# A change to a kernel

A Trainium2 kernel in Tile. Each change is traced through the code before it is run; then its result is given, and at the end why.

## The inputs

From the reference program:

~~~python
D_MODEL = 2048
BATCH = 1
SEQ = 1024
DEPTH = 1
DEC_BATCH = 1
DEC_SEQ = 512
PAST_LEN = 128
MIX_WIDTH = D_MODEL
HEAD_DIM = 128
ATTN_WIDTH = MIX_WIDTH // 2
N_HEADS = ATTN_WIDTH // HEAD_DIM
N_KV = 2
GROUP = N_HEADS // N_KV
KV_WIDTH = N_KV * HEAD_DIM
WINDOW = 128
BLOCK = 128
ROPE_THETA = 10000.0
GMLP_WIDTH = MIX_WIDTH - ATTN_WIDTH
GMLP_HEAD_DIM = 128
N_GMLP_HEADS = GMLP_WIDTH // GMLP_HEAD_DIM
CHUNK = 128
PLE_DIM = 256
EPS = 1e-6
IN_SPLITS = (
    ATTN_WIDTH,
    ATTN_WIDTH + KV_WIDTH,
    ATTN_WIDTH + 2 * KV_WIDTH,
    2 * ATTN_WIDTH + 2 * KV_WIDTH,
    2 * ATTN_WIDTH + 2 * KV_WIDTH + GMLP_WIDTH,
    2 * ATTN_WIDTH + 2 * KV_WIDTH + 2 * GMLP_WIDTH,
)
IN_WIDTH = 2 * ATTN_WIDTH + 2 * KV_WIDTH + 3 * GMLP_WIDTH
kernel_name = "hymba_window_gqa_gmlp_sandwich_ple_encoder"
_drawn_inputs = setup_inputs
def setup_inputs(seed: int = 0) -> dict:
    key = jax.random.key(seed)
    ks = jax.random.split(key, 16)
    f = jnp.float32
    nrm = jax.random.normal
    return {
        "x_prompt": nrm(ks[0], (BATCH, SEQ, D_MODEL), f),
        "x_sample": nrm(ks[1], (DEC_BATCH, DEC_SEQ, D_MODEL), f),
        "p_prompt": nrm(ks[2], (DEPTH, BATCH, SEQ, PLE_DIM), f),
        "p_sample": nrm(ks[3], (DEPTH, DEC_BATCH, DEC_SEQ, PLE_DIM), f),
        "pre_norm_g": 1.0 + 0.05 * nrm(ks[4], (DEPTH, D_MODEL), f),
        "w_in": nrm(ks[5], (DEPTH, D_MODEL, IN_WIDTH), f) * D_MODEL ** -0.5,
        "attn_sink": 0.5 * nrm(ks[6], (DEPTH, N_HEADS), f),
        "gmlp_ln_g": 1.0 + 0.05 * nrm(ks[7], (DEPTH, GMLP_WIDTH), f),
        "gmlp_ln_b": 0.02 * nrm(ks[8], (DEPTH, GMLP_WIDTH), f),
        "gmlp_ws": nrm(ks[9], (DEPTH, N_GMLP_HEADS, CHUNK, CHUNK), f) * CHUNK ** -0.5,
        "gmlp_bs": 1.0 + 0.05 * nrm(ks[10], (DEPTH, N_GMLP_HEADS, CHUNK), f),
        "w_out": nrm(ks[11], (DEPTH, MIX_WIDTH, D_MODEL), f) * MIX_WIDTH ** -0.5,
        "post_norm_g": 1.0 + 0.05 * nrm(ks[12], (DEPTH, D_MODEL), f),
        "w_pe": nrm(ks[13], (DEPTH, PLE_DIM, D_MODEL), f) * PLE_DIM ** -0.5,
        "w_pg": nrm(ks[14], (DEPTH, D_MODEL, D_MODEL), f) * D_MODEL ** -0.5,
    }
def setup_inputs(seed=0):
    import zlib
    import numpy as np
    out = dict(_drawn_inputs(seed))
    spreads = {}
    factors = {'attn_sink': 8.0, 'gmlp_ln_b': 6.411}
    for name, (base, spread) in spreads.items():
        noise = np.random.default_rng([zlib.crc32(name.encode()), seed]).standard_normal(out[name].shape)
        drawn = base * np.exp(spread * noise) if base else spread * noise
        out[name] = __import__('jax').numpy.asarray(drawn.astype(out[name].dtype))
    for name, factor in factors.items():
        out[name] = (out[name] * factor).astype(out[name].dtype)
    return out
~~~

## The kernel

This version passes the check below. Lines that stand in the diff are not repeated here, as marked.

~~~python
# ... lines 1 to 3 stand in the diff
from concourse import mybir
from concourse.masks import make_identity
from concourse._compat import with_exitstack
F32 = mybir.dt.float32
F32R = mybir.dt.float32r
AF = mybir.ActivationFunctionType
ALU = mybir.AluOpType
P = 128
D = 2048
KT = D // P
T = 512
NQ = T // P
# ... lines 16 to 37 stand in the diff
        return psum.tile([P, T], F32, tag="ps", name=name)
    ident = const.tile([P, P], F32, tag="ident", name="ident")
    make_identity(nc, ident)
    ones = const.tile([P, P], F32, tag="ones", name="ones")
    nc.vector.memset(ones, 1.0)
    nhalf = const.tile([P, NQ], F32, tag="nhalf", name="nhalf")
    nc.vector.memset(nhalf, -0.5)
    pre_sb = const.tile([P, KT], F32, tag="pre", name="pre_sb")
    nc.sync.dma_start(out=pre_sb, in_=pre_g)
    late = {}
    def load_late():
        for name, src, shape in (("post", post_g, [P, KT]), ("sink", sink, [P, NH]),
                                 ("mask", mask, [P, 3 * P]), ("ws", wsT, [P, NH * P]),
                                 ("bs", bs, [P, NH * P])):
            t = const.tile(shape, F32, tag=name, name=f"{name}_sb")
            s = src if name not in ("sink", "bs") else src.partition_broadcast(P)
            nc.sync.dma_start(out=t, in_=s)
            late[name] = t
# ... lines 56 to 327 stand in the diff
                t = work(f"{nm}{r}_{hf}")
                nc.sync.dma_start(out=t, in_=src[:, hf * T:(hf + 1) * T].partition_broadcast(P))
# ... lines 330 to 432 stand in the diff
def _columns(w):
    n = w.shape[1] // P
    return w.reshape(KT, P, n, P).transpose(2, 1, 0, 3).reshape(n, P, KT * P)
def _groups(w):
    n = w.shape[1] // T
    return w.reshape(4, 4, P, n, T).transpose(3, 0, 2, 1, 4).reshape(4 * n, P, 4 * T)
def kernel(**inputs):
    import numpy as np
    import concourse.bacc as _bacc
    from concourse.bass_utils import run_bass_kernel_spmd as _run
    a = {k: np.asarray(v) for k, v in inputs.items()}
    xT = np.ascontiguousarray(np.concatenate([a["x_prompt"][0], a["x_sample"][0]], 0).T)
    pT = np.ascontiguousarray(np.concatenate([a["p_prompt"][0, 0], a["p_sample"][0, 0]], 0).T)
# ... lines 446 to 457 stand in the diff
    wall = np.ascontiguousarray(np.concatenate(parts, 0))
    e = np.arange(0, P, 2, dtype=np.float32) / np.float32(P)
    inv = (np.float32(1.0) / (10000.0 ** e.astype(np.float64)).astype(np.float32)).astype(np.float32)
    ang = (np.arange(1024, dtype=np.float32)[None, :] * inv[:, None]).astype(np.float64)
    c, s = np.cos(ang).astype(np.float32), np.sin(ang).astype(np.float32)
    cos = np.ascontiguousarray(np.concatenate([c, c], 0))
    sin = np.ascontiguousarray(np.concatenate([s, -s], 0))
    d = np.arange(P)[:, None] + P - np.arange(3 * P)[None, :]
    mask = np.where(np.abs(d) <= P, 0.0, -1e30).astype(np.float32)
    cn = np.ascontiguousarray
    arrays = {
        "xT": xT, "pT": pT, "wall": wall,
        "pre_g": cn(a["pre_norm_g"][0].reshape(KT, P).T),
        "post_g": cn(a["post_norm_g"][0].reshape(KT, P).T),
        "sink": cn(a["attn_sink"][0].reshape(1, NH)),
        "ln_g": cn(a["gmlp_ln_g"][0].reshape(1, 1024)),
        "ln_b": cn(a["gmlp_ln_b"][0].reshape(1, 1024)),
        "wsT": cn(a["gmlp_ws"][0].transpose(2, 0, 1).reshape(P, NH * P)),
        "bs": cn(a["gmlp_bs"][0].reshape(1, NH * P)),
        "cos": cos, "sin": sin, "mask": mask,
    }
    nc = _bacc.Bacc("TRN2", target_bir_lowering=False, num_devices=1)
    args = [nc.dram_tensor(n, v.shape, F32, kind="ExternalInput").ap() for n, v in arrays.items()]
    args.append(nc.dram_tensor("outT", (D, 3 * T), F32, kind="ExternalOutput").ap())
    with tile.TileContext(nc, schedule_with_timeline_sim=True) as tc:
        tile_encoder_layer(tc, *args)
    r = _run(nc, [arrays], core_ids=[0])
    o = np.asarray(r.results[0]["outT"]).T
    return cn(o[0:1024])[None], cn(o[1024:1536])[None]
~~~

## The check

Each version is built for the chip and then run in the instruction-level simulator with its race detector on. The run must end, and the outputs must be finite and agree with the reference within bounds. A version can fail by a data race, a semaphore race, a deadlock, NaN or inf, wrong values, a read of memory that it has not written, or a refusal by the build. The simulator fills memory that was never written with NaN and refuses most reads of bytes that still belong to an earlier tile. Tile gives a tile its slot at its first write; tiles of one tag take their slots in the order in which the code first writes them, while other ready work may be reordered; a deadlock over slots is found when the kernel is built.

## Change 1, to the kernel above

~~~diff
--- before.py
+++ after.py
@@ -1,3 +1,4 @@
+import heapq
 from contextlib import ExitStack
 import concourse.bass as bass
 import concourse.tile as tile
@@ -16,22 +17,52 @@
 NH = 8
 EPS = 1e-6
 SCALE = float(P) ** -0.5
-NSLOT = 52
+NQUAD = 13
 W_CHUNKS = 78
+class Line:
+    def __init__(self):
+        self.now = 0.0
+        self.jobs = []
+        self.count = 0
+    def spawn(self, gen, after=0.0):
+        self.count += 1
+        job = [gen, False]
+        heapq.heappush(self.jobs, (self.now + after, self.count, job))
+        return job
+    def _step(self):
+        due, c, job = heapq.heappop(self.jobs)
+        self.now = max(self.now, due)
+        try:
+            wait = next(job[0])
+            heapq.heappush(self.jobs, (self.now + wait, c, job))
+        except StopIteration:
+            job[1] = True
+    def spend(self, us):
+        self.now += us
+    def run_due(self):
+        while self.jobs and self.jobs[0][0] <= self.now:
+            self._step()
+    def finish(self, job):
+        while not job[1]:
+            self._step()
 @with_exitstack
 def tile_encoder_layer(ctx: ExitStack, tc: tile.TileContext, xT, pT, wall, pre_g, post_g, sink,
                        ln_g, ln_b, wsT, bs, cos, sin, mask, out):
     nc = tc.nc
     const = ctx.enter_context(tc.tile_pool(name="const", bufs=1))
-    rawp = ctx.enter_context(tc.tile_pool(name="rawp", bufs=2))
+    rawp = ctx.enter_context(tc.tile_pool(name="rawp", bufs=3))
     wp = ctx.enter_context(tc.tile_pool(name="wp", bufs=3))
-    slots = ctx.enter_context(tc.tile_pool(name="slots", bufs=NSLOT))
-    wk = ctx.enter_context(tc.tile_pool(name="wk", bufs=6))
-    att = ctx.enter_context(tc.tile_pool(name="att", bufs=3))
-    small = ctx.enter_context(tc.tile_pool(name="small", bufs=3))
+    quads = ctx.enter_context(tc.tile_pool(name="quads", bufs=NQUAD))
+    wk = ctx.enter_context(tc.tile_pool(name="wk", bufs=5))
+    att = ctx.enter_context(tc.tile_pool(name="att", bufs=2))
+    small = ctx.enter_context(tc.tile_pool(name="small", bufs=2))
     psum = ctx.enter_context(tc.tile_pool(name="psum", bufs=8, space=bass.MemoryType.PSUM))
-    def slot(name, dt=F32):
-        return slots.tile([P, T], dt, tag="slot", name=name)
+    ctx.enter_context(tc.manual_schedule(engines={mybir.EngineType.PE}))
+    line = Line()
+    def quad(name, dt=F32):
+        return quads.tile([P, 4, T], dt, tag="quad", name=name)
+    def pair(name):
+        return quad(f"{name}h", F32R), quad(f"{name}l", F32R)
     def work(name, dt=F32):
         return wk.tile([P, T], dt, tag="wk", name=name)
     def bank(name):
@@ -56,272 +87,329 @@
         t = const.tile([P, NH], F32, tag="nsink", name="nsink_sb")
         nc.vector.tensor_scalar(out=t, in0=late["sink"], scalar1=-1.0, scalar2=None, op0=ALU.mult)
         late["nsink"] = t
-    kT = {p: const.tile([P, 2, 640], F32R, tag=f"kT{p}", name=f"kT_{p}") for p in ("hi", "lo")}
-    v_sb = const.tile([P, 5, 256], F32, tag="v", name="v_sb")
+    kT = [const.tile([P, 2, 640], F32R, tag=f"kT{p}", name=f"kT_{p}") for p in "hl"]
+    v_sb = [const.tile([P, 5, 256], F32R, tag=f"v{p}", name=f"v_{p}") for p in "hl"]
     class Stream:
         def __init__(self):
             self.i = 0
             self.ready = []
-        def pull(self):
-            if self.i >= 3 * W_CHUNKS:
+            self.raws = []
+            self.total = 3 * W_CHUNKS * 2
+            self.loaded = 0
+        def load(self):
+            if self.loaded < self.total:
+                i = self.loaded
+                raw = rawp.tile([P, 1024], F32, tag="raw", name=f"raw{i}")
+                c, h = (i // 2) % W_CHUNKS, i % 2
+                nc.sync.dma_start(out=raw, in_=wall[c, :, h * 1024:(h + 1) * 1024])
+                self.raws.append(raw)
+                self.loaded += 1
+        def split(self):
+            if self.i >= self.total:
                 return
-            raw = rawp.tile([P, 2048], F32, tag="raw", name=f"raw{self.i}")
-            nc.sync.dma_start(out=raw, in_=wall[self.i % W_CHUNKS])
-            halves = []
-            for h in range(2):
-                s = raw[:, h * 1024:(h + 1) * 1024]
-                hi = wp.tile([P, 1024], F32R, tag="whi", name=f"whi{self.i}_{h}")
-                lo = wp.tile([P, 1024], F32R, tag="wlo", name=f"wlo{self.i}_{h}")
-                nc.scalar.activation(hi, s, AF.Copy)
-                nc.vector.tensor_tensor(out=lo, in0=s, in1=hi.bitcast(F32), op=ALU.subtract)
-                halves.append((hi, lo))
-            self.ready.append(halves)
+            if not self.raws:
+                self.load()
+            raw = self.raws.pop(0)
+            hi = wp.tile([P, 1024], F32R, tag="whi", name=f"whi{self.i}")
+            lo = wp.tile([P, 1024], F32R, tag="wlo", name=f"wlo{self.i}")
+            nc.scalar.activation(hi, raw, AF.Copy)
+            nc.vector.tensor_tensor(out=lo, in0=raw, in1=hi.bitcast(F32), op=ALU.subtract)
+            self.ready.append((hi, lo))
             self.i += 1
+            while len(self.raws) < 2 and self.loaded < self.total:
+                self.load()
         def next(self):
-            while len(self.ready) < 2 and self.i < 3 * W_CHUNKS:
-                self.pull()
+            while len(self.ready) < 2 and self.i < self.total:
+                self.split()
             return self.ready.pop(0)
     stream = Stream()
-    def mm3(ps, l, r, start, stop, **kw):
+    def mm3(ps, l, r, start, stop, us, **kw):
         nc.tensor.matmul(ps, lhsT=l[0], rhs=r[0], start=start, stop=False, **kw)
         nc.tensor.matmul(ps, lhsT=l[0], rhs=r[1], start=False, stop=False, **kw)
         nc.tensor.matmul(ps, lhsT=l[1], rhs=r[0], start=False, stop=stop, **kw)
-    def cut(pair, a, b):
-        return pair[0][:, a:b], pair[1][:, a:b]
-    def split(src, name, alloc=slot):
-        hi, lo = alloc(f"{name}h", F32R), alloc(f"{name}l", F32R)
-        nc.scalar.activation(hi, src, AF.Copy)
-        nc.vector.tensor_tensor(out=lo, in0=src, in1=hi.bitcast(F32), op=ALU.subtract)
-        return hi, lo
+        line.spend(3 * us)
+    def cut(pr, a, b):
+        return pr[0][:, a:b], pr[1][:, a:b]
+    def tile_of(prs, k):
+        pr = prs[k // 4]
+        return pr[0][:, k % 4, :], pr[1][:, k % 4, :]
+    def split_to(src, dst):
+        nc.scalar.activation(dst[0], src, AF.Copy)
+        nc.vector.tensor_tensor(out=dst[1], in0=src, in1=dst[0].bitcast(F32), op=ALU.subtract)
     def column(acts, name):
-        w = stream.next()
         ps = bank(f"ps_{name}")
         for k in range(KT):
+            if k % 8 == 0:
+                w = stream.next()
             a = (k % 8) * P
-            mm3(ps, cut(w[k // 8], a, a + P), acts[k], k == 0, k == KT - 1)
+            mm3(ps, cut(w, a, a + P), tile_of(acts, k), k == 0, k == KT - 1, 0.213)
+            line.run_due()
         return ps
-    def group(acts, name):
+    def group(acts, name, need=None):
         pss = [bank(f"ps_{name}{c}") for c in range(4)]
-        for ch in range(4):
-            w = stream.next()
-            for k in range(ch * 4, ch * 4 + 4):
-                for c in range(4):
-                    a = (k % 2) * 512 + c * P
-                    mm3(pss[c], cut(w[(k % 4) // 2], a, a + P), acts[k], k == 0, k == KT - 1)
+        for k in range(KT):
+            if k % 2 == 0:
+                w = stream.next()
+            if need is not None:
+                need(k)
+            for c in range(4):
+                a = (k % 2) * 512 + c * P
+                mm3(pss[c], cut(w, a, a + P), tile_of(acts, k), k == 0, k == KT - 1, 0.213)
+            line.run_due()
         return pss
     def rstd_of(acc, name, n=NQ):
         ps = bank(f"ps_ss_{name}")
         for t in range(n):
             nc.tensor.matmul(ps[:, t:t + 1], lhsT=acc[:, t * P:(t + 1) * P], rhs=ones[:, 0:1],
                              start=True, stop=True)
-        col = small.tile([P, NQ], F32, tag="rstd", name=f"rstd_{name}")
+        col = small.tile([P, NQ], F32, tag=f"rstd{n}", name=f"rstd_{name}")
         nc.vector.tensor_scalar(out=col[:, 0:n], in0=ps[:, 0:n], scalar1=1.0 / D, scalar2=EPS,
                                 op0=ALU.mult, op1=ALU.add)
         nc.gpsimd.tensor_tensor(out=col[:, 0:n], in0=col[:, 0:n], in1=nhalf[:, 0:n], op=ALU.pow)
         return col
-    def over_partitions(col, name, alloc):
+    def diag_of(col, name):
         dg = work(f"dg_{name}")
         nc.vector.tensor_tensor(out=dg.rearrange("p (t q) -> p t q", t=NQ),
                                 in0=ident.unsqueeze(1).broadcast_to([P, NQ, P]),
                                 in1=col.unsqueeze(2).broadcast_to([P, NQ, P]), op=ALU.mult)
+        return dg
+    def over_partitions(dg, name, b):
         ps = bank(f"ps_b_{name}")
         nc.tensor.matmul(ps, lhsT=ones, rhs=dg, start=True, stop=True)
-        b = alloc(f"rb_{name}")
+        line.spend(0.85)
         nc.scalar.activation(b, ps, AF.Copy)
-        return b
-    rB = {}
-    rcol = {}
-    acc_pool = ctx.enter_context(tc.tile_pool(name="accp", bufs=1))
-    def accum(acc, k, sq, eng):
-        if k == 0:
+    def accum(acc, first, sq, eng):
+        if first:
             eng.tensor_copy(out=acc, in_=sq)
         else:
             eng.tensor_tensor(out=acc, in0=acc, in1=sq, op=ALU.add)
-    def prep_h(r, todo, k0, k1):
-        if k0 == 0:
-            todo["h"] = []
-            todo["acc"] = acc_pool.tile([P, T], F32, tag="acc", name=f"accx{r}")
+    def prep_h(r, st, k0, k1):
         for k in range(k0, k1):
+            if k == 0:
+                st["h"] = []
+                st["acc"] = wk.tile([P, T], F32, tag="acc", name=f"accx{r}", bufs=1)
+            if k % 4 == 0:
+                st["h"].append(pair(f"h{r}_{k // 4}"))
             x = work(f"x{r}_{k}")
             nc.sync.dma_start(out=x, in_=xT[k * P:(k + 1) * P, r * T:(r + 1) * T])
-            hi, lo = slot(f"h{r}_{k}h", F32R), slot(f"h{r}_{k}l", F32R)
+            hi, lo = tile_of(st["h"], k)
             nc.scalar.activation(hi, x, AF.Copy, scale=pre_sb[:, k:k + 1])
             nc.vector.scalar_tensor_tensor(out=lo, in0=x, scalar=pre_sb[:, k:k + 1],
                                            in1=hi.bitcast(F32), op0=ALU.mult, op1=ALU.subtract)
-            todo["h"].append((hi, lo))
-            sq = work(f"sqx{r}_{k}")
-            nc.scalar.activation(sq, x, AF.Square)
-            accum(todo["acc"], k, sq, nc.gpsimd)
-    def prep_extra():
-        hx = []
-        acc = acc_pool.tile([P, P], F32, tag="accx", name="acc_ex", bufs=1)
-        for j in range(4):
-            x = work(f"xe{j}")
-            xv = x.rearrange("p (k t) -> p k t", k=4)
-            nc.sync.dma_start(out=xv, in_=xT[j * 512:(j + 1) * 512, T:T + P]
-                              .rearrange("(k p) t -> p k t", p=P))
-            hi, lo = slot(f"hx{j}h", F32R), slot(f"hx{j}l", F32R)
-            sq = work(f"sqe{j}")
-            nc.scalar.activation(sq, x, AF.Square)
-            for i in range(4):
-                k, s = 4 * j + i, slice(i * P, (i + 1) * P)
-                nc.scalar.activation(hi[:, s], x[:, s], AF.Copy, scale=pre_sb[:, k:k + 1])
-                nc.vector.scalar_tensor_tensor(out=lo[:, s], in0=x[:, s], scalar=pre_sb[:, k:k + 1],
-                                               in1=hi[:, s].bitcast(F32), op0=ALU.mult, op1=ALU.subtract)
-                hx.append((hi[:, s], lo[:, s]))
-                accum(acc, k, sq[:, s], nc.gpsimd)
-        return hx, acc
-    def rope(src, c, s, dsts, name, n):
+            nc.scalar.activation(x, x, AF.Square)
+            accum(st["acc"], k == 0, x, nc.gpsimd)
+    def prep_extra(st, j):
+        if j == 0:
+            st["hx"] = pair("hx")
+            st["accx"] = wk.tile([P, P], F32, tag="accx", name="acc_ex", bufs=1)
+        x = work(f"xe{j}")
+        nc.sync.dma_start(out=x.rearrange("p (k t) -> p k t", k=4),
+                          in_=xT[j * 512:(j + 1) * 512, T:T + P].rearrange("(k p) t -> p k t", p=P))
+        hi, lo = st["hx"][0][:, j, :], st["hx"][1][:, j, :]
+        for i in range(4):
+            k, s = 4 * j + i, slice(i * P, (i + 1) * P)
+            nc.scalar.activation(hi[:, s], x[:, s], AF.Copy, scale=pre_sb[:, k:k + 1])
+            nc.vector.scalar_tensor_tensor(out=lo[:, s], in0=x[:, s], scalar=pre_sb[:, k:k + 1],
+                                           in1=hi[:, s].bitcast(F32), op0=ALU.mult, op1=ALU.subtract)
+        nc.scalar.activation(x, x, AF.Square)
+        for i in range(4):
+            accum(st["accx"], 4 * j + i == 0, x[:, i * P:(i + 1) * P], nc.gpsimd)
+    def rope(src, c, s, dst, name, n):
         a, b = work(f"ra_{name}"), work(f"rb_{name}")
         nc.vector.tensor_tensor(out=a[:, 0:n], in0=src, in1=c, op=ALU.mult)
         nc.vector.tensor_tensor(out=b[0:64, 0:n], in0=src[64:128], in1=s[64:128], op=ALU.mult)
         nc.vector.tensor_tensor(out=b[64:128, 0:n], in0=src[0:64], in1=s[0:64], op=ALU.mult)
-        nc.gpsimd.tensor_tensor(out=a[:, 0:n], in0=a[:, 0:n], in1=b[:, 0:n], op=ALU.add)
-        hi, lo = dsts
-        nc.scalar.activation(hi, a[:, 0:n], AF.Copy)
-        nc.vector.tensor_tensor(out=lo, in0=a[:, 0:n], in1=hi.bitcast(F32), op=ALU.subtract)
-    def block(r, cur, nxt):
+        nc.vector.tensor_tensor(out=a[:, 0:n], in0=a[:, 0:n], in1=b[:, 0:n], op=ALU.add)
+        split_to(a[:, 0:n], dst)
+    def block(r, st, nxt):
         if r == 0:
-            prep_h(0, cur, 0, 1)
-            stream.pull()
-            prep_h(0, cur, 1, KT)
-            hx, acc_ex = prep_extra()
+            for j in range(4):
+                prep_h(0, st, 4 * j, 4 * j + 1)
+                prep_extra(st, j)
+                prep_h(0, st, 4 * j + 1, 4 * j + 4)
         elif r == 1:
-            for p in ("hi", "lo"):
+            for p in range(2):
                 nc.vector.tensor_copy(out=kT[p][:, :, 0:256], in_=kT[p][:, :, 384:640].bitcast(F32))
-            nc.gpsimd.tensor_copy(out=v_sb[:, 0:2, :], in_=v_sb[:, 3:5, :])
-        acts = cur["h"]
+                nc.gpsimd.tensor_copy(out=v_sb[p][:, 0:2, :], in_=v_sb[p][:, 3:5, :].bitcast(F32))
+        h = st["h"]
         t0 = 1 if r == 1 else 0
         nk = T - t0 * P
         ps_k = [bank(f"ps_k{r}_{i}") for i in range(2)]
         ps_v = [bank(f"ps_v{r}_{i}") for i in range(2)]
         ps_x = bank("ps_x") if r == 0 else None
-        for ch in range(4):
-            w = stream.next()
-            for k in range(4 * ch, 4 * ch + 4):
-                a = (k % 2) * 512
-                wt = w[(k % 4) // 2]
-                for i in range(2):
-                    mm3(ps_k[i][:, 0:nk], cut(wt, a + i * P, a + (i + 1) * P),
-                        cut(acts[k], t0 * P, T), k == 0, k == KT - 1)
-                for t in range(t0, NQ):
-                    mm3(ps_v[t // 2][:, (t % 2) * 256:(t % 2) * 256 + 256],
-                        cut(acts[k], t * P, (t + 1) * P), cut(wt, a + 256, a + 512),
-                        k == 0 and (t % 2 == 0 or t == t0), k == KT - 1, skip_group_check=True)
-                if r == 0:
-                    mm3(ps_x, hx[k], cut(wt, a, a + 512), k == 0, k == KT - 1)
+        for k in range(KT):
+            if k % 2 == 0:
+                w = stream.next()
+            a = (k % 2) * 512
+            act = tile_of(h, k)
+            for i in range(2):
+                mm3(ps_k[i][:, 0:nk], cut(w, a + i * P, a + (i + 1) * P), cut(act, t0 * P, T),
+                    k == 0, k == KT - 1, nk / 2400.)
+            for t in range(t0, NQ):
+                mm3(ps_v[t // 2][:, (t % 2) * 256:(t % 2) * 256 + 256],
+                    cut(act, t * P, (t + 1) * P), cut(w, a + 256, a + 512),
+                    k == 0 and (t % 2 == 0 or t == t0), k == KT - 1, 0.109, skip_group_check=True)
+            if r == 0:
+                hx = st["hx"]
+                s = slice((k % 4) * P, (k % 4 + 1) * P)
+                mm3(ps_x, [hx[p][:, k // 4, s] for p in range(2)], cut(w, a, a + 512),
+                    k == 0, k == KT - 1, 0.213)
+            line.run_due()
         if r == 0:
             load_late()
-        rc = rstd_of(cur["acc"], f"pre{r}")
-        rb = over_partitions(rc, f"pre{r}", lambda n: wk.tile([P, T], F32, tag="rb", name=n, bufs=1))
-        pos = T if r == 1 else 0
-        cs = []
-        for nm, src in (("cos", cos), ("sin", sin)):
-            t = wk.tile([P, T], F32, tag=nm, name=f"{nm}{r}", bufs=1)
-            nc.sync.dma_start(out=t, in_=src[:, pos:pos + T])
-            nc.vector.tensor_tensor(out=t, in0=t, in1=rb, op=ALU.mult)
-            cs.append(t)
+        rb = wk.tile([P, T], F32, tag="rb", name=f"rb{r}", bufs=1)
+        cs = [wk.tile([P, T], F32, tag=nm, name=f"{nm}{r}", bufs=1) for nm in ("cos", "sin")]
+        shared = {}
         k0 = 256 if r == 1 else 0
-        for i in range(2):
-            rope(ps_k[i][:, 0:nk], cs[0][:, t0 * P:T], cs[1][:, t0 * P:T],
-                 [kT[p][:, i, k0:k0 + nk] for p in ("hi", "lo")], f"k{r}_{i}", nk)
-        for t in range(t0, NQ):
-            nc.scalar.activation(v_sb[:, t + (1 if r == 1 else 0), :],
-                                 ps_v[t // 2][:, (t % 2) * 256:(t % 2) * 256 + 256], AF.Copy,
-                                 scale=rc[:, t:t + 1])
-        if r == 0:
-            rx = rstd_of(acc_ex, "ex", 1)
-            nc.scalar.activation(v_sb[:, 4, :], ps_x[:, 256:512], AF.Copy, scale=rx[:, 0:1])
-            kx = work("kx")
-            nc.scalar.activation(kx[:, 0:256], ps_x[:, 0:256], AF.Copy, scale=rx[:, 0:1])
-            ps_t = bank("ps_kxt")
+        def finish_kv():
+            yield 3.0
+            rc = shared["rc"] = rstd_of(st["acc"], f"pre{r}")
+            dg = diag_of(rc, f"pre{r}")
+            vs = [(t, t + (1 if r == 1 else 0), ps_v[t // 2][:, (t % 2) * 256:(t % 2) * 256 + 256],
+                   rc[:, t:t + 1]) for t in range(t0, NQ)]
+            if r == 0:
+                rx = rstd_of(st["accx"], "ex", 1)
+                vs.append((4, 4, ps_x[:, 256:512], rx[:, 0:1]))
+            for t, b, src, sc in vs:
+                v = work(f"v{r}_{t}")
+                nc.scalar.activation(v[:, 0:256], src, AF.Copy, scale=sc)
+                split_to(v[:, 0:256], [x[:, b, :] for x in v_sb])
+            yield 4.0
+            over_partitions(dg, f"pre{r}", rb)
+            pos = T if r == 1 else 0
+            for t, src in zip(cs, (cos, sin)):
+                nc.sync.dma_start(out=t, in_=src[:, pos:pos + T])
+                nc.vector.tensor_tensor(out=t, in0=t, in1=rb, op=ALU.mult)
             for i in range(2):
-                nc.tensor.transpose(ps_t[:, i * P:(i + 1) * P], kx[:, i * P:(i + 1) * P], ident)
-            ct = work("cos_ex")
-            nc.sync.dma_start(out=ct[:, 0:P], in_=cos[:, T:T + P])
-            nc.sync.dma_start(out=ct[:, P:2 * P], in_=sin[:, T:T + P])
-            for i in range(2):
-                rope(ps_t[:, i * P:(i + 1) * P], ct[:, 0:P], ct[:, P:2 * P],
-                     [kT[p][:, i, 512:640] for p in ("hi", "lo")], f"kx{i}", P)
-        mix = [None] * KT
+                rope(ps_k[i][:, 0:nk], cs[0][:, t0 * P:T], cs[1][:, t0 * P:T],
+                     [x[:, i, k0:k0 + nk] for x in kT], f"k{r}_{i}", nk)
+            if r == 0:
+                kx = work("kx")
+                nc.scalar.activation(kx[:, 0:256], ps_x[:, 0:256], AF.Copy, scale=rx[:, 0:1])
+                yield 3.0
+                ps_t = bank("ps_kxt")
+                for i in range(2):
+                    nc.tensor.transpose(ps_t[:, i * P:(i + 1) * P], kx[:, i * P:(i + 1) * P], ident)
+                ct = work("cos_ex")
+                nc.sync.dma_start(out=ct[:, 0:P], in_=cos[:, T:T + P])
+                nc.sync.dma_start(out=ct[:, P:2 * P], in_=sin[:, T:T + P])
+                for i in range(2):
+                    rope(ps_t[:, i * P:(i + 1) * P], ct[:, 0:P], ct[:, P:2 * P],
+                         [x[:, i, 512:640] for x in kT], f"kx{i}", P)
+        kv_job = line.spawn(finish_kv())
+        mix = [None] * 4
         qb0 = 1 if r == 1 else 0
         nkb = 4 if r == 2 else 5
-        def attend(i, q, sga):
-            g = i // 4
-            nm = small.tile([P, NQ], F32, tag="nm", name=f"nm{r}_{i}")
-            sm = small.tile([P, NQ], F32, tag="sm", name=f"sm{r}_{i}")
-            es = small.tile([P, NQ], F32, tag="es", name=f"es{r}_{i}")
-            ps_, spans = [], []
-            for n in range(NQ):
-                b0, b1 = max(0, qb0 + n - 1), min(nkb, qb0 + n + 2)
-                m0 = (b0 - (qb0 + n - 1)) * P
-                w = (b1 - b0) * P
-                s = bank(f"ps_s{r}_{i}_{n}")
-                mm3(s[:, 0:w], cut(q, n * P, (n + 1) * P),
-                    [kT[p][:, g, b0 * P:b1 * P] for p in ("hi", "lo")], True, True)
-                p = att.tile([P, 384], F32, tag="p", name=f"p{r}_{i}_{n}", bufs=5)
+        def attend(g, n, q):
+            nm = small.tile([P, 4], F32, tag="nm", name=f"nm{r}_{g}_{n}")
+            sm = small.tile([P, 4], F32, tag="sm", name=f"sm{r}_{g}_{n}")
+            es = small.tile([P, 4], F32, tag="es", name=f"es{r}_{g}_{n}")
+            b0, b1 = max(0, qb0 + n - 1), min(nkb, qb0 + n + 2)
+            m0 = (b0 - (qb0 + n - 1)) * P
+            w = (b1 - b0) * P
+            ps_ = []
+            for i in range(4):
+                hd = 4 * g + i
+                s = bank(f"ps_s{r}_{hd}_{n}")
+                mm3(s[:, 0:w], [x[:, i, n * P:(n + 1) * P] for x in q],
+                    [x[:, g, b0 * P:b1 * P] for x in kT], True, True, w / 2400.)
+                p = att.tile([P, 384], F32, tag="p", name=f"p{r}_{hd}_{n}", bufs=6)
                 nc.vector.tensor_tensor_reduce(out=p[:, 0:w], in0=s[:, 0:w],
                                                in1=late["mask"][:, m0:m0 + w], op0=ALU.add, op1=ALU.min,
-                                               scale=-SCALE, scalar=late["nsink"][:, i:i + 1],
-                                               accum_out=nm[:, n:n + 1])
-                nc.scalar.activation(p[:, 0:w], p[:, 0:w], AF.Exp, scale=-1.0, bias=nm[:, n:n + 1],
-                                     accum_out=sm[:, n:n + 1])
+                                               scale=-SCALE, scalar=late["nsink"][:, hd:hd + 1],
+                                               accum_out=nm[:, i:i + 1])
+                nc.scalar.activation(p[:, 0:w], p[:, 0:w], AF.Exp, scale=-1.0, bias=nm[:, i:i + 1],
+                                     accum_out=sm[:, i:i + 1])
                 ps_.append(p)
-                spans.append((b0, b1))
-            nc.scalar.activation(es, nm, AF.Exp, bias=late["sink"][:, i:i + 1])
+                yield 1.5
+            nc.vector.tensor_tensor(out=es, in0=nm, in1=late["sink"][:, 4 * g:4 * g + 4], op=ALU.add)
+            nc.scalar.activation(es, es, AF.Exp)
             nc.vector.tensor_tensor(out=sm, in0=sm, in1=es, op=ALU.add)
             nc.vector.reciprocal(out=sm, in_=sm)
-            o = bank(f"ps_o{r}_{i}")
+            for i in range(4):
+                nc.vector.tensor_scalar(out=ps_[i][:, 0:w], in0=ps_[i][:, 0:w],
+                                        scalar1=sm[:, i:i + 1], scalar2=None, op0=ALU.mult)
+            yield 5.0
+            pts = []
+            for b in range(b1 - b0):
+                tp = bank(f"ps_t{r}_{g}_{n}_{b}")
+                for i in range(4):
+                    nc.tensor.transpose(tp[:, i * P:(i + 1) * P], ps_[i][:, b * P:(b + 1) * P], ident)
+                line.spend(0.43)
+                pt = [att.tile([P, T], F32R, tag=f"pt{x}", name=f"pt{x}{r}_{g}_{n}_{b}") for x in "hl"]
+                split_to(tp, pt)
+                pts.append(pt)
+                if b < b1 - b0 - 1:
+                    yield 1.0
+            yield 3.0
+            o = bank(f"ps_o{r}_{g}_{n}")
+            for b in range(b0, b1):
+                mm3(o, [x[:, b, g * P:(g + 1) * P] for x in v_sb], pts[b - b0], b == b0, b == b1 - 1, 0.213)
+            a = mix[g][:, :, n * P:(n + 1) * P]
+            nc.vector.tensor_tensor(out=a, in0=o.rearrange("p (i q) -> p i q", i=4), in1=a, op=ALU.mult)
+        jobs = []
+        for g in range(2):
+            sga = mix[g] = quad(f"mixa{r}_{g}")
+            for i in range(4):
+                ps = column(h, f"ga{r}_{4 * g + i}")
+                if g == 0 and i == 0:
+                    line.finish(kv_job)
+                nc.vector.tensor_tensor(out=sga[:, i, :], in0=ps, in1=rb, op=ALU.mult)
+            nc.scalar.activation(sga, sga, AF.Silu)
+            q = pair(f"q{r}_{g}")
+            for i in range(4):
+                ps = column(h, f"q{r}_{4 * g + i}")
+                rope(ps, cs[0], cs[1], [x[:, i, :] for x in q], f"q{r}_{4 * g + i}", T)
             for n in range(NQ):
-                b0, b1 = spans[n]
-                w = (b1 - b0) * P
-                p = ps_[n]
-                nc.vector.tensor_scalar(out=p[:, 0:w], in0=p[:, 0:w], scalar1=sm[:, n:n + 1],
-                                        scalar2=None, op0=ALU.mult)
-                tp = bank(f"ps_t{r}_{i}_{n}")
-                for b in range(b1 - b0):
-                    nc.tensor.transpose(tp[:, b * P:(b + 1) * P], p[:, b * P:(b + 1) * P], ident)
-                pt = att.tile([P, 384], F32, tag="pt", name=f"pt{r}_{i}_{n}")
-                nc.scalar.activation(pt[:, 0:w], tp[:, 0:w], AF.Copy)
-                for b in range(b0, b1):
-                    nc.tensor.matmul(o[:, n * P:(n + 1) * P], lhsT=v_sb[:, b, g * P:(g + 1) * P],
-                                     rhs=pt[:, (b - b0) * P:(b - b0 + 1) * P],
-                                     start=b == b0, stop=b == b1 - 1)
-            nc.vector.tensor_tensor(out=sga, in0=o, in1=sga, op=ALU.mult)
-            mix[i] = sga
-        def gate(ps, name, fn):
-            t = work(f"{name}_t")
-            nc.vector.tensor_tensor(out=t, in0=ps, in1=rb, op=ALU.mult)
-            return t
-        for j in range(NH // 2):
-            gts = []
-            for i in (2 * j, 2 * j + 1):
-                ps = column(acts, f"ga{r}_{i}")
-                t = gate(ps, f"ga{r}_{i}", AF.Silu)
-                gts.append(t)
-            sg = []
-            for i, t in zip((2 * j, 2 * j + 1), gts):
-                s = slot(f"sga{r}_{i}")
-                nc.scalar.activation(s, t, AF.Silu)
-                sg.append(s)
-            for i in (2 * j, 2 * j + 1):
-                ps = column(acts, f"q{r}_{i}")
-                q = [slot(f"q{p}{r}_{i}", F32R) for p in "hl"]
-                rope(ps, cs[0], cs[1], q, f"q{r}_{i}", T)
-                attend(i, q, sg[i - 2 * j])
-        vn = [[None, None] for _ in range(NQ)]
+                jobs.append(line.spawn(attend(g, n, q), 7.0 + 9.0 * n))
+        def up(hf):
+            gu = mix[2 + hf] = quad(f"gu{r}_{hf}")
+            for i in range(4):
+                ps = column(h, f"u{r}_{4 * hf + i}")
+                nc.vector.tensor_tensor(out=gu[:, i, :], in0=ps, in1=rb, op=ALU.mult)
+            nc.scalar.activation(gu, gu, AF.Gelu)
+        def gate(hf):
+            for i in range(4):
+                ps = column(h, f"gg{r}_{4 * hf + i}")
+                t = work(f"gg{r}_{4 * hf + i}")
+                nc.vector.tensor_tensor(out=t, in0=ps, in1=rb, op=ALU.mult)
+                nc.scalar.activation(t, t, AF.Silu)
+                g = mix[2 + hf][:, i, :]
+                nc.gpsimd.tensor_tensor(out=g, in0=g, in1=t, op=ALU.mult)
+        vn = [None, None]
+        def mixing(hf):
+            for i in range(4):
+                hd = 4 * hf + i
+                pm = bank(f"ps_m{r}_{hd}")
+                for t in range(NQ):
+                    nc.tensor.matmul(pm[:, t * P:(t + 1) * P], lhsT=vn[hf][:, t, i * P:(i + 1) * P],
+                                     rhs=late["ws"][:, hd * P:(hd + 1) * P], start=True, stop=True)
+                    line.spend(0.214)
+                m = work(f"m{r}_{hd}")
+                nc.vector.tensor_tensor(out=m.rearrange("p (t q) -> p t q", t=NQ),
+                                        in0=pm.rearrange("p (t q) -> p t q", t=NQ),
+                                        in1=late["bs"][:, hd * P:(hd + 1) * P].unsqueeze(1)
+                                        .broadcast_to([P, NQ, P]), op=ALU.add)
+                g = mix[2 + hf][:, i, :]
+                nc.gpsimd.tensor_tensor(out=g, in0=g, in1=m, op=ALU.mult)
+                yield 2.0
+        up(0)
         for hf in range(2):
             pss = [bank(f"ps_vg{r}_{hf}_{t}") for t in range(NQ)]
-            for ch in range(4):
-                w = stream.next()
-                for k in range(4 * ch, 4 * ch + 4):
-                    a = (k % 2) * 512
-                    for t in range(NQ):
-                        mm3(pss[t], cut(acts[k], t * P, (t + 1) * P),
-                            cut(w[(k % 4) // 2], a, a + 512), k == 0, k == KT - 1)
+            for k in range(KT):
+                if k % 2 == 0:
+                    w = stream.next()
+                a = (k % 2) * 512
+                for t in range(NQ):
+                    mm3(pss[t], cut(tile_of(h, k), t * P, (t + 1) * P), cut(w, a, a + 512),
+                        k == 0, k == KT - 1, 0.213)
+                line.run_due()
+            if hf == 0:
+                for j in jobs:
+                    line.finish(j)
+            vn[hf] = quad(f"vn{r}_{hf}")
             for t in range(NQ):
-                vn[t][hf] = slot(f"vn{r}_{t}_{hf}")
-                nc.scalar.activation(vn[t][hf], pss[t], AF.Gelu, scale=rc[:, t:t + 1])
+                nc.scalar.activation(vn[hf][:, t, :], pss[t], AF.Gelu, scale=shared["rc"][:, t:t + 1])
         lnw = []
         for nm, src in (("lng", ln_g), ("lnb", ln_b)):
             for hf in range(2):
@@ -330,103 +418,96 @@
                 lnw.append(t)
         mv = small.tile([P, NQ, 2], F32, tag="mv", name=f"mv{r}")
         for t in range(NQ):
-            st = small.tile([P, 2, 6], F32, tag="st", name=f"st{r}_{t}")
+            sb = small.tile([P, 2, 6], F32, tag="st", name=f"st{r}_{t}")
             for hf in range(2):
-                nc.vector.bn_stats(out=st[:, hf, :], in_=vn[t][hf])
-            nc.vector.bn_aggr(out=mv[:, t, :], in_=st)
+                nc.vector.bn_stats(out=sb[:, hf, :], in_=vn[hf][:, t, :])
+            nc.vector.bn_aggr(out=mv[:, t, :], in_=sb)
         rv = small.tile([P, NQ], F32, tag="rv", name=f"rv{r}")
         nc.vector.tensor_scalar(out=rv, in0=mv[:, :, 1], scalar1=EPS, scalar2=None, op0=ALU.add)
         nc.gpsimd.tensor_tensor(out=rv, in0=rv, in1=nhalf, op=ALU.pow)
         for hf in range(2):
             for t in range(NQ):
-                z = vn[t][hf]
+                z = vn[hf][:, t, :]
                 nc.vector.tensor_scalar(out=z, in0=z, scalar1=mv[:, t, 0:1], scalar2=rv[:, t:t + 1],
                                         op0=ALU.subtract, op1=ALU.mult)
                 nc.gpsimd.tensor_tensor(out=z, in0=z, in1=lnw[hf], op=ALU.mult)
                 nc.vector.tensor_tensor(out=z, in0=z, in1=lnw[2 + hf], op=ALU.add)
-        for hf in range(2):
-            gu = []
-            for i in range(4 * hf, 4 * hf + 4):
-                ps = column(acts, f"u{r}_{i}")
-                t = slot(f"gu{r}_{i}")
-                nc.vector.tensor_tensor(out=t, in0=ps, in1=rb, op=ALU.mult)
-                gu.append(t)
-            for t in gu:
-                nc.scalar.activation(t, t, AF.Gelu)
-            for i in range(4 * hf, 4 * hf + 4):
-                pm = bank(f"ps_m{r}_{i}")
-                for t in range(NQ):
-                    nc.tensor.matmul(pm[:, t * P:(t + 1) * P],
-                                     lhsT=vn[t][hf][:, (i % 4) * P:(i % 4 + 1) * P],
-                                     rhs=late["ws"][:, i * P:(i + 1) * P], start=True, stop=True)
-                m = work(f"m{r}_{i}")
-                nc.vector.tensor_tensor(out=m.rearrange("p (t q) -> p t q", t=NQ),
-                                        in0=pm.rearrange("p (t q) -> p t q", t=NQ),
-                                        in1=late["bs"][:, i * P:(i + 1) * P].unsqueeze(1)
-                                        .broadcast_to([P, NQ, P]), op=ALU.add)
-                g = gu[i % 4]
-                nc.gpsimd.tensor_tensor(out=g, in0=g, in1=m, op=ALU.mult)
-            for i in range(4 * hf, 4 * hf + 4):
-                ps = column(acts, f"gg{r}_{i}")
-                t = work(f"gg{r}_{i}")
-                nc.vector.tensor_tensor(out=t, in0=ps, in1=rb, op=ALU.mult)
-                nc.scalar.activation(t, t, AF.Silu)
-                nc.vector.tensor_tensor(out=gu[i % 4], in0=gu[i % 4], in1=t, op=ALU.mult)
-                mix[NH + i] = gu[i % 4]
-        mx = [split(mix[k], f"mx{r}_{k}") for k in range(KT)]
+        mj = line.spawn(mixing(0), 24.0)
+        gate(0)
+        line.finish(mj)
+        mj = line.spawn(mixing(1), 12.0)
+        up(1)
+        line.finish(mj)
+        gate(1)
+        mx = []
+        for j in range(4):
+            pr = pair(f"mx{r}_{j}")
+            for i in range(4):
+                split_to(mix[j][:, i, :], [x[:, i, :] for x in pr])
+            mx.append(pr)
         ys = []
-        accy = acc_pool.tile([P, T], F32, tag="acc", name=f"accy{r}")
+        accy = wk.tile([P, T], F32, tag="acc", name=f"accy{r}", bufs=1)
         def leave_y(ps, k):
-            y = slot(f"y{r}_{k}")
-            nc.scalar.activation(y, ps, AF.Copy, scale=late["post"][:, k:k + 1])
+            if k % 4 == 0:
+                ys.append(quad(f"y{r}_{k // 4}"))
+            nc.scalar.activation(ys[k // 4][:, k % 4, :], ps, AF.Copy, scale=late["post"][:, k:k + 1])
             sq = work(f"sqy{r}_{k}")
             nc.scalar.activation(sq, ps, AF.Square)
-            accum(accy, k, sq, nc.gpsimd)
-            ys.append(y)
+            accum(accy, k == 0, sq, nc.vector if k > 12 else nc.gpsimd)
         for k, ps in enumerate(group(mx, f"y{r}_")):
             leave_y(ps, k)
         for k in range(4, KT):
             leave_y(column(mx, f"y{r}_{k}"), k)
-        pp = []
+        pq = quad(f"pp{r}", F32R)
         for k in range(2):
             t = work(f"p{r}_{k}")
             nc.sync.dma_start(out=t, in_=pT[k * P:(k + 1) * P, r * T:(r + 1) * T])
-            pp.append(split(t, f"pp{r}_{k}"))
+            split_to(t, [pq[:, k, :], pq[:, 2 + k, :]])
+        ryb = wk.tile([P, T], F32, tag="rb", name=f"ryb{r}", bufs=1)
+        x2 = []
+        def norm_y():
+            yield 3.0
+            dg = diag_of(rstd_of(accy, f"post{r}"), f"post{r}")
+            yield 4.0
+            over_partitions(dg, f"post{r}", ryb)
+            for k in range(KT):
+                if k % 4 == 0:
+                    x2.append(pair(f"x2{r}_{k // 4}"))
+                x = work(f"xr{r}_{k}")
+                nc.sync.dma_start(out=x, in_=xT[k * P:(k + 1) * P, r * T:(r + 1) * T])
+                y = ys[k // 4][:, k % 4, :]
+                nc.gpsimd.tensor_tensor(out=y, in0=y, in1=ryb, op=ALU.mult)
+                nc.vector.tensor_tensor(out=x, in0=x, in1=y, op=ALU.add)
+                split_to(x, tile_of(x2, k))
+        nj = line.spawn(norm_y())
         pe = []
-        for c in range(2):
-            w = stream.next()
-            for j in range(8):
-                ps = bank(f"ps_pe{r}_{8 * c + j}")
-                for k in range(2):
-                    a = (j % 4) * 256 + k * P
-                    mm3(ps, cut(w[j // 4], a, a + P), pp[k], k == 0, k == 1)
-                t = slot(f"pe{r}_{8 * c + j}")
-                nc.scalar.activation(t, ps, AF.Copy)
-                pe.append(t)
-        ry = rstd_of(accy, f"post{r}")
-        ryb = over_partitions(ry, f"post{r}", work)
-        x2 = []
-        for k in range(KT):
-            x = work(f"xr{r}_{k}")
-            nc.sync.dma_start(out=x, in_=xT[k * P:(k + 1) * P, r * T:(r + 1) * T])
-            nc.gpsimd.tensor_tensor(out=ys[k], in0=ys[k], in1=ryb, op=ALU.mult)
-            nc.vector.tensor_tensor(out=x, in0=x, in1=ys[k], op=ALU.add)
-            x2.append(split(x, f"x2{r}_{k}"))
+        for j in range(16):
+            if j % 4 == 0:
+                w = stream.next()
+                pe.append(quad(f"pe{r}_{j // 4}"))
+            ps = bank(f"ps_pe{r}_{j}")
+            for k in range(2):
+                a = (j % 4) * 256 + k * P
+                mm3(ps, cut(w, a, a + P), [pq[:, k, :], pq[:, 2 + k, :]], k == 0, k == 1, 0.213)
+            line.run_due()
+            nc.scalar.activation(pe[-1][:, j % 4, :], ps, AF.Copy)
+        line.finish(nj)
         def leave(ps, k):
             s = work(f"sg{r}_{k}")
             nc.scalar.activation(s, ps, AF.Sigmoid)
-            nc.vector.tensor_tensor(out=s, in0=s, in1=pe[k], op=ALU.mult)
-            nc.gpsimd.tensor_tensor(out=s, in0=s, in1=x2[k][1].bitcast(F32), op=ALU.add)
-            nc.vector.tensor_tensor(out=s, in0=s, in1=x2[k][0].bitcast(F32), op=ALU.add)
+            nc.vector.tensor_tensor(out=s, in0=s, in1=pe[k // 4][:, k % 4, :], op=ALU.mult)
+            hi, lo = tile_of(x2, k)
+            nc.gpsimd.tensor_tensor(out=s, in0=s, in1=lo.bitcast(F32), op=ALU.add)
+            nc.vector.tensor_tensor(out=s, in0=s, in1=hi.bitcast(F32), op=ALU.add)
             nc.sync.dma_start(out=out[k * P:(k + 1) * P, r * T:(r + 1) * T], in_=s)
         for k, ps in enumerate(group(x2, f"pg{r}_")):
             leave(ps, k)
         for k in range(4, KT):
             leave(column(x2, f"pg{r}_{k}"), k)
-            if nxt is not None and k - 4 < 10:
+            if nxt is not None and k < 12:
                 prep_h(r + 1, nxt, k - 4, k - 3)
         if nxt is not None:
-            prep_h(r + 1, nxt, 10, KT)
+            prep_h(r + 1, nxt, 8, KT)
     state = [{}, {}, {}]
     for r in range(3):
         block(r, state[r], state[r + 1] if r < 2 else None)
@@ -446,12 +527,8 @@
     w_in, w_out, w_pe, w_pg = a["w_in"][0], a["w_out"][0], a["w_pe"][0], a["w_pg"][0]
     q, ga = _columns(w_in[:, 0:1024]), _columns(w_in[:, 1536:2560])
     u, gg = _columns(w_in[:, 2560:3584]), _columns(w_in[:, 4608:5632])
-    parts = [_groups(w_in[:, 1024:1536])]
-    for j in range(4):
-        parts += [ga[2 * j:2 * j + 2], q[2 * j:2 * j + 2]]
-    parts.append(_groups(w_in[:, 3584:4608]))
-    for j in range(2):
-        parts += [u[4 * j:4 * j + 4], gg[4 * j:4 * j + 4]]
+    parts = [_groups(w_in[:, 1024:1536]), ga[0:4], q[0:4], ga[4:8], q[4:8], u[0:4],
+             _groups(w_in[:, 3584:4608]), gg[0:4], u[4:8], gg[4:8]]
     parts += [_groups(w_out[:, 0:512]), _columns(w_out[:, 512:])]
     parts.append(w_pe.reshape(2, P, 2, 8, P).transpose(2, 1, 3, 0, 4).reshape(2, P, 2048))
     parts += [_groups(w_pg[:, 0:512]), _columns(w_pg[:, 512:])]
~~~

### Trace

1. Hunks in order.
 - Header: `heapq`, `NQUAD = 13`, and class `Line`, a host clock that interleaves generators by estimated microseconds.
 - Pools: `rawp` 3, `quads` 13 of [P,4,T], `wk` 5, `att` 2, `small` 2, and `manual_schedule` on PE.
 - Stream: half-chunk `raw`, `whi`, `wlo`. `v_sb` becomes a hi/lo pair, as `kT` already was.
 - `column`/`group`: call `line.run_due()` after each k.
 - Prep, rope, `finish_kv`, `attend`: generators, with PSUM tag `ps`, and tags `p` (6) and `pt` (2).
 - gMLP: `up`, `gate`, `mixing` as functions or generators over `mix[2 + hf]`.
 - Tail: `mx`, `y`, `norm_y`, `pe`, `leave` on quads.
 - Host: weight parts reordered.

2. Space. Quads 13 × 8192 = 106496; raw 12288; whi and wlo 24576; wk 10240; acc, accx, rb, cos, sin 8704; p 9216; pt 8192. Constants: ident and ones 1024, mask 1536, ws and bs 8192, kT 10240, v 10240, small ones about 224, so 31456. `small` is about 576. Total 211744 bytes. The Trainium skill's SBUF page gives about 208 KiB usable, 212992 bytes. About 1.2 KiB is left, so it fits.

3. Weight order. The host gives kv, ga0-3, q0-3, ga4-7, q4-7, u0-3, vg, gg0-3, u4-7, gg4-7. The code consumes kv, then per g four `ga` and four `q`, `up(0)`, two vg groups, `gate(0)`, `up(1)`, `gate(1)`. They agree. A column takes two halves (`k % 8 == 0`), a group eight (`k % 2 == 0`), and pe four (`j % 4 == 0`), which matches 78 × 2 halves per block.

4. Do quads deadlock early? Block 0: h 8, hx 2, mixa0 1, q0 pair 2, total 13. `mixa` for g=1 and q1h take the hx slots after the kv matmuls. q1l needs a q0 tile released. Its first write follows five columns, about 51 µs, while attend jobs start at 7, 16, 25 and 34 and issue their four scores within roughly 6 to 8 µs. The score reads therefore precede it in PE order, and no cycle forms.

5. PSUM at kv: ps_k 2, ps_v 2, ps_x 1, one column and two `ps_ss` make 8. The `ps_b` bank waits for a `ps_ss` bank that `tensor_scalar` frees, and that needs no later PE work. Before the first use of `rb`, `line.finish(kv_job)` runs, so `rb`, `cs` and `shared["rc"]` are written first.

6. `pt` has two slots for up to three blocks. The third pair waits for the first, whose reader is the b0 product in `mm3(o, ...)`. That product is earlier in PE order than the one needing the third pair, and the third transposes need no `pt`. It closes. For `p`, the third score tile of the next job waits on the earlier job's transposes, while PE needs only banks meanwhile.

7. vn0 is written after `line.finish(j)` for every attend job, so the q1 pair is free: h 8, mixa 2, gu0, vn0, vn1 make 13. gu1 needs a release. `line.finish(mj)` after `gate(0)` puts every read of vn0 in program order first, so gu1 takes a freed slot.

8. `mixing(0)` is spawned after `up(0)` has completed, so its reads of `mix[2]` follow the Gelu. Does `mixing(1)` have the same guarantee? The lines are `mj = line.spawn(mixing(1), 12.0)`, then `up(1)`, then `line.finish(mj)`. The spawn comes before `up(1)`, and `column` runs due jobs inside it.

9. Run this by hand with N the clock at the spawn; the earlier jobs are finished. Each k spends 3 × 0.213 = 0.639, so a column is 10.22 µs.
 - `up(1)` sets `mix[3] = quad("gu..1")`. Column u4 ends at N+10.22, then `gu[:, 0, :]` is written by `tensor_tensor(out=gu[:, i, :], in0=ps, in1=rb)`.
 - Column u5: after its third k the clock is N+12.14, at or past N+12. `run_due` steps `mixing(1)` with i=0. It emits four matmuls on vn1 (spends 0.856), `m`, and `nc.gpsimd.tensor_tensor(out=g, in0=g, in1=m, op=ALU.mult)` on `mix[3][:, 0, :]`. Those bytes hold the raw u, since the Gelu is not yet issued.
 - `yield 2.0` makes the next step due near N+15.0. Column u5 ends only near N+21. So i=1 runs inside u5, and the multiply reads `mix[3][:, 1, :]`, for which no write has been issued.
 - i=2 follows near N+18, also inside u5, reading `[:, 2, :]`, and i=3 near N+21, around the end of u5 or start of u6, reading `[:, 3, :]`. Both come before their writers.

10. Can the dependency tracking repair this? Tile orders accesses as traced. The reads of slices 1 to 3 are traced before the writes, so the later DVE writes wait for them, not the other way round. The slot belonged to a tile such as vn0, so those bytes still hold an earlier tile's data in the new tile. Only `[:, 0, :]` was written through gu1.

11. Had the bytes been readable, the numbers would also be wrong. Slice 0 becomes `Gelu(u*m)` where the layer needs `Gelu(u)*m`, because `nc.scalar.activation(gu, gu, AF.Gelu)` is issued after the multiply. Slices 1 to 3 would lose `m` altogether, being overwritten by u·rb. That comes later than the refused read.

12. Remaining places. In `norm_y`, x2 needs 8 quads beside y 4, pq 1 and two pe; y quads are freed as x2 fills, so it advances. Prefetch of h at k=8 has one slot from pe1, and its lo half waits for pe2, freed by `leave` of k=11; the held `x` tiles are at most three of five `wk` slots by then, so `leave(11)` still gets its tile. The four `lnw` tiles occupy `wk` while the z loop needs no other work tile. No other fault appears.

13. Weighing. The early start of `mixing(1)` follows from host arithmetic alone, so it holds on every schedule, in block 0 first. It is met as a read of gu1 slices that nothing has written and that belong to an older tile. Wrong values rank behind it. The forecast is a refused read of unwritten or stale tile data.

Verdict before the run: it reads memory that it has not written, or goes out of bounds (chance of passing: 3 in 100).

### Result

The version read memory that it had not written, or went out of bounds.

~~~text
RuntimeError: Attempt to read data for sbuf tensor gu0_1_3500 (id: 437) accessed memory that's potentially conflicting with
  - vn0_0_2902 (line 63, id: 369)
~~~

## Trying a fix

Steps 8 to 10 found this fault: the message's gu0_1 is `mix[3]` of block 0, filled by `up(1)`, and vn0_0 is the earlier tile on its bytes. A repair must spawn `mixing(1)` after `up(1)`; `gate(1)` can then overlap it, as `gate(0)` does `mixing(0)`.

~~~diff
--- before.py
+++ after.py
@@ -436,8 +436,8 @@
         gate(0)
         line.finish(mj)
+        up(1)
         mj = line.spawn(mixing(1), 12.0)
-        up(1)
+        gate(1)
         line.finish(mj)
-        gate(1)
         mx = []
         for j in range(4):
~~~

All four slices and the Gelu of gu0_1 are now traced before any multiply by `m`. The multiplies by `t` and `m` commute and share one engine. The quad count stays 13: h 8, mix 4, vn1 1, with vn1 read before `mx` begins. The four columns of `gate(1)` share banks and work tiles with `mixing(1)`, as in the first half. A later fault that the refused read hid remains the main risk. Chance of passing: 87 in 100.

The patched version passed the check.

The run confirms that the refused read is gone and that no second fault was hidden behind it; the patched version was not run on a chip. The patch cures the fault: the Gelu is issued before the first multiply by `m`. It gives up the overlap of `mixing(1)` with `up(1)`. The "must" in the try is too strong, since the code shows another place (not run): inside `mixing`, the multiply alone could be held back until `up(1)` has ended.

## Why change 1 failed

The deciding rule comes from the check: most reads of bytes that still belong to an earlier tile are refused, the multiply by `m` here among them, and tracing the write after the read cannot repair it. Before the change no clock placed these lines: each half issued the writes of u·rb, the Gelu, and then the multiply by `m` in straight order.

A chip would be harmed (not run): by the code's order slice 0 becomes Gelu(u·m), and slices 1 to 3 lose m.

The trace in hindsight. Steps 8 to 10 decided it, and step 7 had already foreseen that `gu1` needs the slot that `vn0` gives up. Step 9 is false in its later times: its end of u5 leaves out the job's own 0.856 per head, and its head times leave out the wait for the next `run_due`, so i=2 runs at N+18.97, not near N+18. "Column u5 ends only near N+21" should be N+23.87 (20.45 + 4 × 0.856). Its i=3, "near N+21, around the end of u5 or start of u6", runs at N+22.38, before u5's last k. All four heads therefore run inside u5, and the conclusion holds. Step 1 is also false in calling prep and rope generators: `prep_h`, `prep_extra` and `rope` contain no `yield`, though nothing later rests on it. The result settles the doubt in step 10 about which old tile. The wrong values of step 11 share this cause, and the patched version does not have them.

To carry over. When work moves into clock-driven generators, check that each read in the generator is issued after the writes it needs. A spawn after those writes is enough for that; for an earlier spawn, replay the clock through the calls between spawn and finish, including the time that the job itself spends.
